# A change to a kernel

A Trainium2 kernel in raw Bass. Each change is traced through the code before it is run; then its result is given, and at the end why.

## The inputs

From the reference program:

~~~python
D_MODEL = 1024
BATCH = 1
SEQ = 256
DEPTH = 2
N_MIXERS = 2
N_HEADS = 16
HEAD_DIM = D_MODEL // N_HEADS
BLOCK_Q = 128
POOL_WINDOWS = (2, 4, 8, 16)
N_POOL_GROUPS = len(POOL_WINDOWS)
POOL_GROUP = D_MODEL // N_POOL_GROUPS
D_FF = 2816
PLE_DIM = 256
EPS = 1e-6
N_MIXERS_2 = 3
HEAD_DIM_2 = 64
N_HEADS_2 = D_MODEL // HEAD_DIM_2
D_FF_2 = 4 * D_MODEL
ROPE_THETA = 10000.0
NORM_EPS = 1e-6
NEG_INF = -1e30
NSA_KV_GROUPS = 4
NSA_CMP_LEN = 32
NSA_CMP_STRIDE = 16
NSA_CMP_HIDDEN = 4 * HEAD_DIM_2
NSA_SEL_LEN = 64
NSA_TOP_N = 16
NSA_WINDOW = 512
NSA_SEL_QBLOCK = 32
NSA_FORCE_BONUS = 1000.0
FOX_QBLOCK = 128
SWA_KV_HEADS = 2
SWA_WINDOW = 128
BAND_QBLOCK = 128
N_LAYERS_A = len(range(0, DEPTH, N_MIXERS_2))
N_LAYERS_B = len(range(1, DEPTH, N_MIXERS_2))
N_LAYERS_C = len(range(2, DEPTH, N_MIXERS_2))
_drawn_inputs = setup_inputs
def setup_inputs(seed=0):
    out = dict(first_inputs(seed))
    for name, value in second_inputs(seed + 1).items():
        if name != "x":
            out[name + "_2"] = value
    return out
def setup_inputs(seed=0):
    import zlib
    import numpy as np
    out = dict(_drawn_inputs(seed))
    spreads = {}
    factors = {'q_norm': 4.208, 'k_norm': 4.619, 'norm_ple': 5.321}
    for name, (base, spread) in spreads.items():
        noise = np.random.default_rng([zlib.crc32(name.encode()), seed]).standard_normal(out[name].shape)
        drawn = base * np.exp(spread * noise) if base else spread * noise
        out[name] = jnp.asarray(drawn.astype(out[name].dtype))
    for name, factor in factors.items():
        out[name] = (out[name] * factor).astype(out[name].dtype)
    return out
~~~

## The kernel

This version passes the check below. Parts that the changes do not touch are left out, as marked.

~~~python
from contextlib import ExitStack
import numpy as np
import concourse.bass as bass
from concourse import mybir
P = 128
TOKENS, DM = 256, 1024
TT = TOKENS // P
KC = DM // P
HEADS, DH = 16, 64
PAIRS = HEADS // 2
SLOT_HEAD = (0, 2, 1, 3)
GROUPS = 4
# ... lines 13 to 17 left out
HID = 4 * 256 + 8
# ... lines 19 to 21 left out
NCMP = (TOKENS - CMP_LEN) // CMP_STRIDE + 1
NWIN = GROUPS * NCMP
# ... lines 24 to 26 left out
QSCALE = DH ** -0.5
# ... lines 28 to 54 left out
QT, KT = 6144, 8192
# ... lines 56 to 58 left out
NSA_WIN = 3072
NSA_K, NSA_V = NSA_WIN, NSA_WIN + 960
NSA_DUP = 9216
TABLE = 4992
GATES = 5888
# ... lines 64 to 77 left out
        self.sem = ctx.enter_context(nc.semaphore(name))
        self.free = free
        self.seen = {}
    def due(self, who, step=1, turn=None):
        v = self.seen.get(who, 0 if who == "pe" else self.free) + step
        self.seen[who] = v
        if turn is not None:
            v = v + turn.i * turn.each[self]
        return self.sem, v
# ... lines 87 to 89 left out
def network_kernel(nc, stream, x_in, consts_in, cols_in, p_in, count_in, table_in, out):
# ... lines 91 to 101 left out
    with ctx:
# ... lines 103 to 108 left out
        hid_hi, hid_lo = sb("hid_hi", HID, f32r), sb("hid_lo", HID, f32r)
# ... lines 110 to 119 left out
        def at(off, n):
            return arena[:, off:off + n]
        def f(ap):
            return ap.bitcast(f32)
        NST = [(sil[:, 0:1024], at(ACT_AT, 512)), (at(QT, 1024), spare[:, 0:512])]
        LOGS = at(0, 1024), at(1024, 512)
        LOGW = [(at(1536, 1024), at(2560, 512)), (at(3072, 1024), at(ACT_AT + 512, 512)),
                (at(KT + 512, 1024), at(QT + 1024, 512)), (at(QT + 1536, 1024), at(KT + 1536, 512))]
# ... lines 128 to 130 left out
        QS = [sil[:, 0:512], sil[:, 512:1024]]
        GATES_T, HIDC = at(NSA_TURNED + 768, TOKENS), at(NSA_WIN + 256, 2 * CMP_HID)
        HIDK, HIDV = at(NSA_WIN + 768, 256), at(ACT_AT, 1024)
        CMP_V = at(NSA_WIN + 896, 1024)
# ... lines 135 to 142 left out
        def cmp_turned(thread):
            return at(NSA_WIN + thread * 256, 256)
# ... lines 145 to 148 left out
        FORGET, PICK = hid_hi[:, 512:512 + TOKENS], hid_hi[:, 768:768 + HEADS]
# ... lines 150 to 188 left out
        hi_done, lo_done, unit_used = S("hi_done"), S("lo_done"), S("unit_used")
# ... lines 190 to 206 left out
        t_full, tA_done, tB_done = S("t_full"), S("tA_done"), S("tB_done")
        coef_ready, pA_ready, pB_ready = S("coef_ready"), S("pA_ready"), S("pB_ready")
        zeros_ready = S("zeros_ready")
        cos_done, rot_full, rope_done, dup_full, dup_act, taken, nsa_v = (
            S("cos_done"), S("rot_full"), S("rope_done"), S("dup_full"), S("dup_act"), S("taken"), S("nsa_v"))
        gate_exp, gates_turned, hid_exp, masks_ready = S("gate_exp"), S("gates_turned"), S("hid_exp"), S("masks_ready")
        gatesT_ready, hidT_full, hidcV_ready, hid_cmp = S("gatesT_ready"), S("hidT_full"), S("hidcV_ready"), S("hid_cmp")
        gates_ready, win_tmp, win_hi, win_ready = S("gates_ready"), S("win_tmp"), S("win_hi"), S("win_ready")
        hidc_ready, cmp_full, cmp_kv = S("hidc_ready"), S("cmp_full"), S("cmp_kv")
# ... lines 216 to 247 left out
        def _(pe):
# ... lines 249 to 355 left out
            def down(u, h, first, last, t=None):
                unit_ready(u, t)
                pe.wait_ge(*hid_split.due(me, turn=t))
                for b in range(4):
                    for c in range(HC):
                        for m in (2 * b, 2 * b + 1):
                            mm = tile3(half(4, m), u, c * DM + m * P, chunk(hid_hi, h + c), chunk(hid_lo, h + c),
# ... lines 363 to 367 left out
            def down_rows(u, h, first, last, t=None, free=None):
                unit_ready(u, t)
                pe.wait_ge(*hid_split.due(me, turn=t))
                for b in range(4):
                    if free and b == 2:
                        pe.wait_ge(*free)
                    for c in range(HC):
                        a = c * DM + b // 2 * 512
                        mm = three(out_bank(b), lhs(hid_hi, h + c, b % 2), lhs(hid_lo, h + c, b % 2), unit_cols(w_hi, u, a, 512),
# ... lines 377 to 433 left out
            def stick(s, u0):
# ... lines 435 to 456 left out
                def scores(g):
                    if g:
                        pe.wait_ge(*z_used.due(me))
                    for s in range(HG):
                        h = HG * g + SLOT_HEAD[s]
                        nc.tensor.matmul(A(0, s, 0, 256), head(KT, h, 0, P), head(QT, h), start=True, stop=True)
                        if s == 2:
                            pe.wait_ge(*even_done.due(me))
                        mm = nc.tensor.matmul(bank(2, s * P, P), head(KT, h, P, P), head(QT, h, P, P), start=True, stop=True)
                        if s == 1:
                            mm.then_inc(even_done.sem, 1)
                    mm.then_inc(z_full.sem, 1)
# ... lines 469 to 478 left out
                def weighted(g):
                    pe.wait_ge(*w_ready.due(me))
                    wA, wB = LOGW[g]
                    for s in range(HG):
                        j = SLOT_HEAD[s]
                        h = HG * g + j
                        r, o = DH * (h % 2), (6 + g % 2) * 512 + (j // 2) * TOKENS
                        v0, v1 = at(QKV + 4096 + h * DH, DH), at(QKV + 4096 + DM + h * DH, DH)
                        nc.tensor.matmul(ps[r:r + DH, o:o + 256], v0, wA[:, s * 256:(s + 1) * 256], start=True, stop=False, skip_group_check=True)
                        mm = nc.tensor.matmul(ps[r:r + DH, o + P:o + 256], v1, wB[:, s * P:(s + 1) * P], start=False, stop=True, skip_group_check=True)
                    mm.then_inc(hT_full.sem, 1)
                def second_half():
                    pe.wait_ge(*tr_dve.due(me, 2))
                scores(0)
                second_half()
                columns([u0 + 10, u0 + 11], mid={2: lambda: scores(1), 5: lambda: scores(2)}, own=6)
                after(0)
                scores(3)
# ... lines 497 to 499 left out
                for n in range(GROUPS):
                    weighted(n)
# ... lines 502 to 505 left out
            def fox(s, u0):
                heads_before = hT_ready.seen[me] + KC
                def unit(i, mid={}):
# ... lines 509 to 512 left out
                    elif i > 3:
                        g, part = divmod(i - 4, 3)
                        if part < 2:
                            pe.wait_ge(qk_taken.sem, 2 * g + part + 1)
# ... lines 517 to 544 left out
                def scores(g):
# ... lines 546 to 553 left out
                    for s in range(HG):
                        h = HG * g + SLOT_HEAD[s]
                        nc.tensor.matmul(A(0, s, 0, 256), head(QT, h, P, P), head(KT, h, 0, 256), start=False, stop=True, skip_group_check=True)
                        if s == 2:
                            pe.wait_ge(*even_done.due(me))
                        mm = nc.tensor.matmul(bank(2, s * P, P), head(QT, h, 0, P), head(KT, h, 0, P), start=False, stop=True, skip_group_check=True)
# ... lines 560 to 562 left out
                def transposed(g):
                    pe.wait_ge(*pB_ready.due(me))
                    pe.wait_ge(*pA_ready.due(me))
                    for s in range(HG):
                        sA, sB = at(s * 256, 256), at(1024 + s * P, P)
                        nc.tensor.transpose(A(0, s, 0, P), sB, ident)
                        nc.tensor.transpose(A(0, s, P, P), sA[:, 0:P], ident)
                        mm = nc.tensor.transpose(bank(2, s * P, P), sA[:, P:256], ident)
                    mm.then_inc(t_full.sem, 1)
                def weighted(g):
                    pe.wait_ge(*tA_done.due(me))
# ... lines 574 to 588 left out
                def output(u):
                    for k in range(KC):
                        if k % 2 == 0:
                            pe.wait_ge(hT_ready.sem, heads_before + k // 2 + 1)
                        project_rows(u, k, heads_chunk(hid_hi, hT_hi, k), heads_chunk(hid_lo, hT_lo, k),
                                     {3: {3: lambda: transposed(3)}, 4: {2: lambda: weighted(3)}}.get(k, {}))
                logits_and_first()
                unit(1, {2: lambda: sums(s), 6: lambda: spread(7)})
                unit(2, {7: forget_columns})
                unit(3, {1: lambda: scores(0)})
                unit(4)
                unit(5, {4: lambda: transposed(0), 6: lambda: weighted(0), 7: lambda: scores(1)})
                unit(6)
                unit(7)
                unit(8, {2: lambda: transposed(1), 4: lambda: weighted(1), 5: lambda: scores(2)})
                unit(9)
                unit(10)
                unit(11, {0: lambda: transposed(2), 2: lambda: weighted(2), 3: lambda: scores(3)})
# ... lines 607 to 615 left out
            def nsa(s, u0):
                heads_before = hT_ready.seen[me] + KC
                def q_of(h, a):
                    return arena[rows_of(h), QT + (h // (2 * HG) * HG + h % HG) * TOKENS + a:][:, 0:P]
# ... lines 620 to 623 left out
                def unit(i, b, mid={}):
                    u = u0 + i
                    unit_ready(u)
                    for k in range(KC):
                        if k in mid:
                            mid[k]()
                        for m in range(2):
                            mm = tile3(half(b, m), u, (2 * k + m) * P, chunk(hT_hi, k), chunk(hT_lo, k), k == 0 and m == 0, k == KC - 1)
                    mm.then_inc(unit_used.sem, 1)
                def values(i, b, mid={}):
                    u = u0 + i
                    unit_ready(u)
                    for k in range(KC):
                        if k in mid:
                            mid[k]()
                        for m in range(2):
                            mm = three(half(b, m), lhs(hT_hi, k, m), lhs(hT_lo, k, m), unit_cols(w_hi, u, k * 256, 256),
                                       unit_cols(w_lo, u, k * 256, 256), k == 0 and m == 0, k == KC - 1)
                    mm.then_inc(unit_used.sem, 1)
                def compress_weights(i, b, kv, mid={}):
                    pe.wait_ge(*win_ready.due(me))
                    for j in range(CMP_LEN // 2):
                        if j in mid:
                            mid[j]()
                        u, w = u0 + i + j // 8, j * NWIN
                        if j % 8 == 0:
                            unit_ready(u)
                        a = (j % 8) * CMP_HID
                        mm = three(bank(b, 0, CMP_HID), hid_hi[:, w:w + P], hid_lo[:, w:w + P], unit_cols(w_hi, u, a, CMP_HID),
                                   unit_cols(w_lo, u, a, CMP_HID), j == 0, j == CMP_LEN // 2 - 1)
                        if j % 8 == 7:
                            mm.then_inc(unit_used.sem, 1)
                def rot(n, b):
                    pe.wait_ge(taken.sem, {1: 1, 2: 3, 3: 4, 4: 5, 5: 6, 6: 7, 7: 8}[n])
                    nc.tensor.matmul(bank(b), table("swap"), QS[(n - 1) % 2], start=True, stop=True).then_inc(rot_full.sem, 1)
                def first_rot():
                    pe.wait_ge(row_in.sem, 64)
                    rot(1, 0)
# ... lines 662 to 670 left out
                def duplicate_keys():
                    pe.wait_ge(rope_done.sem, 1)
# ... lines 673 to 679 left out
                def scores(n):
                    thread, g, br, pair = nsa_job(n)
                    a = 2 * thread
                    pe.wait_ge(rope_done.sem, {0: 3, 1: 4, 2: 5, 3: 5, 4: 5, 5: 6, 6: 6}.get(n // 2, 7))
# ... lines 684 to 700 left out
                def transposed(n):
                    thread, g, br, pair = nsa_job(n)
                    a = 2 * thread
                    eA, eB = exps(n)
                    pe.wait_ge(*pB_ready.due(me))
                    if br == "cmp":
                        for qt in range(TT):
                            mm = nc.tensor.transpose(bank(a, 256 + qt * P, P), eA[:, qt * P:(qt + 1) * P], ident)
                    else:
                        pe.wait_ge(*pA_ready.due(me))
                        for r in range(2):
                            nc.tensor.transpose(bank(a, r * 256, P), eB[:, r * P:(r + 1) * P], ident)
                            nc.tensor.transpose(bank(a, r * 256 + P, P), eA[:, r * 256:r * 256 + P], ident)
                            mm = nc.tensor.transpose(bank(a + 1, r * P, P), eA[:, r * 256 + P:(r + 1) * 256], ident)
                    mm.then_inc(t_full.sem, 1)
                def weighted(n):
                    thread, g, br, pair = nsa_job(n)
                    step = 2 * (n // 10) + pair
                    pe.wait_ge(*tA_done.due(me))
                    pe.wait_ge(*tB_done.due(me))
                    pe.wait_ge(nsa_v.sem, 1 if br == "slc" else 2)
                    if step:
                        pe.wait_ge(hT_ready.sem, heads_before + step)
                    else:
                        pe.wait_ge(rope_done.sem, 4)
# ... lines 726 to 732 left out
                def weighted_cmp(first, pair):
                    for thread in range(2):
                        g = first + thread
                        mm = nc.tensor.matmul(bank(7, thread * TOKENS, TOKENS), CMP_V[:, g * 256 + pair * P:g * 256 + (pair + 1) * P], cmp_turned(thread),
                                              start=False, stop=True, skip_group_check=True)
                    mm.then_inc(hT_full.sem, 1)
                def turn_hidden():
                    pe.wait_ge(*hidc_ready.due(me, 2))
                    for kv in range(2):
                        for fc in range(2):
                            mm = nc.tensor.transpose(bank(5, kv * 128 + fc * 64, NWIN), HIDC[0:NWIN, kv * CMP_HID + fc * P:kv * CMP_HID + (fc + 1) * P], ident[0:NWIN, 0:NWIN])
                    mm.then_inc(hidT_full.sem, 1)
                def compress():
# ... lines 746 to 756 left out
                def piece(k, b):
                    pe.wait_ge(hT_ready.sem, heads_before + k // 4 * 2 + k % 2 + 1)
                    if (k, b) == (0, 0):
                        pe.wait_ge(rope_done.sem, 7)
# ... lines 761 to 768 left out
                        mm.then_inc(unit_used.sem, 2)
                    elif k == KC - 1:
                        mm.then_inc(acc_full.sem, 1)
                def steady(n, fill=()):
                    transposed(n)
                    for k, b in fill:
                        piece(k, b)
# ... lines 776 to 784 stand in the diff
                    if k == 6:
                        sums(s)
                    pe.wait_ge(*hT_ready.due(me))
                    for j in range(2):
                        for m in range(2):
                            mm = tile3(half(j, m), u0 + j, (2 * k + m) * P, chunk(hT_hi, k), chunk(hT_lo, k), k == 0 and m == 0, k == KC - 1)
                        if k == KC - 1:
                            mm.then_inc(unit_used.sem, 1)
                unit(2, 2, {2: lambda: spread(7)})
                unit(3, 3, {3: first_rot, 5: duplicate_values, 7: lambda: rot(2, 2)})
                unit_ready(u0 + 4)
                for k in range(KC):
                    mm = tile3(half(6, 0), u0 + 4, k * P, chunk(hT_hi, k), chunk(hT_lo, k), k == 0, k == KC - 1)
                mm.then_inc(unit_used.sem, 1)
                pe.wait_ge(rstd_read.sem, rstd_reads(s))
                unit(5, 7, {0: lambda: rot(3, 3), 2: duplicate_keys, 5: turn_gates, 6: lambda: scores(0), 7: lambda: scores(1)})
# ... lines 801 to 822 stand in the diff
                steady(9, ((2, 2),))
                weighted_cmp(0, 1)
                steady(10, ((1, 0), (1, 1)))
                steady(11, ((1, 2),))
                steady(12, ((3, 0), (3, 1)))
# ... lines 828 to 835 stand in the diff
                steady(18, ((6, 0), (6, 1)))
                steady(19, ((6, 2),))
                weighted_cmp(2, 1)
                hT_ready.due(me, GROUPS)
                for k in (5, 7):
                    for b in range(3):
# ... lines 842 to 844 left out
            def pool(s, u0):
# ... lines 846 to 853 left out
                for c in range(KC):
# ... lines 855 to 857 left out
                    for tt in range(TT):
                        rhs = unit_cols(w_hi, ub, (tt * 4 + c // 2) * TOKENS, TOKENS)
                        dst = bank(c // 2, (c % 2) * TOKENS, TOKENS)
                        nc.tensor.matmul(dst, pool_u(hid_hi, hT_hi, c // 4, tt, c % 4 * P, P), rhs, start=tt == 0, stop=False, skip_group_check=True)
# ... lines 862 to 868 left out
                for g in range(4):
                    pe.wait_ge(*hT_ready.due(me))
                    for m in (2 * g, 2 * g + 1):
                        for c in range(2):
                            mm = tile3(half(4, m), ug, (g * 2 + c) * 256 + (m % 2) * P, pooled_chunk(hid_hi, hT_hi, g, c), pooled_chunk(hid_lo, hT_lo, g, c),
                                       c == 0 and m % 2 == 0, c == 1)
                    mm.then_inc((acc_full if g < 3 else unit_used).sem, 1)
            def ple(s, u0):
# ... lines 877 to 881 left out
                for m in range(KC):
                    for c in range(2):
                        mm = tile3(half(4, m), u0 + 4, c * DM + m * P, chunk(hid_hi, c), chunk(hid_lo, c),
# ... lines 885 to 892 left out
        def _(act):
            me = "act"
            def split_to(n, t=None):
                n = min(n, units_total)
                while split[me] < n:
                    u = split[me]
                    split[me] += 1
                    more = t.i * t.units if t else 0
                    act.wait_ge(raw_in[u % RAW].sem, 16 * (u // RAW + 1) + (t.i * (16 * t.units // RAW) if t else 0))
                    if u >= RING:
                        act.wait_ge(unit_used.sem, u - RING + 1 + more)
                    r = u % RAW
                    nc.scalar.activation(unit_cols(w_hi, u, 0, UNIT), raw[:, r * UNIT:(r + 1) * UNIT], ACT.Copy).then_inc(hi_done.sem, 1)
# ... lines 906 to 908 left out
            def prepare(s):
                if s and stages[s - 1][0] == "ple":
                    act.wait_ge(unit_used.sem, starts[s] - 1)
                for b in range(4):
# ... lines 913 to 915 left out
                    for c in (2 * b, 2 * b + 1):
                        if s > 0:
                            act.wait_ge(*x_ready.due(me))
                        nc.scalar.activation(chunk(hT_hi, c), xs(c), ACT.Copy, scale=C("gains", s * KC + c, 1)).then_inc(hT_hi_done.sem, 1)
                    nc.scalar.activation(at(SQUARES + b * 512, 512), xs(2 * b, 2), ACT.Square).then_inc(squares_ready.sem, 1)
            def norm_rows(end, ahead):
# ... lines 922 to 929 left out
                for b in (0, 2):
                    nc.scalar.activation(rows_of_out(b), out_bank(b), ACT.Copy, scale=rstd[:, 0:1]).then_inc(copied_act.sem, 1)
            def ffn(s, u0):
                def one(j, u, t=None):
# ... lines 934 to 943 left out
                    nc.scalar.activation(chunk(hid_hi, HC if last else 0, HC), at(ACT_AT, 512), ACT.Copy).then_inc(hid_hi_done.sem, 1)
# ... lines 945 to 957 left out
            def mlp(s, u0):
                def one(j, used, ahead, t=None, free=None):
# ... lines 960 to 966 left out
                    nc.scalar.activation(chunk(hid_hi, j % 2 * HC, HC), at(ACT_AT, 512), ACT.Copy).then_inc(hid_hi_done.sem, 1)
# ... lines 968 to 980 left out
            def evacuate(dst, parts=1, own=None):
# ... lines 982 to 984 left out
                nc.scalar.activation(dst, src if parts == 1 else src.rearrange("p (s d) -> p s d", s=parts), ACT.Copy, scale=rstd[:, 0:1]).then_inc(proj_free[0].sem, 1)
            def transposed_high(n):
                act.wait_ge(*hT_full.due(me))
                nc.scalar.activation(chunk(hT_hi, 2 * n, 2), bank(6 + n % 2), ACT.Copy).then_inc(hT_hi_done.sem, 1)
            def stick(s, u0):
                act.wait_ge(rstd_ready.sem, norm_of[s] + 1)
                for i in range(2):
                    for b, off in enumerate((0, DM)):
# ... lines 993 to 995 left out
                        if b == 1:
                            for half in range(2):
                                act.wait_ge(*qk_full.due(me))
                                nc.scalar.activation(at(i * DM + QT + half * 512, 512), bank(6 + half), ACT.Copy, scale=q_gain8).then_inc(tr_act.sem, 1)
# ... lines 1000 to 1009 left out
                def copy(n):
                    act.wait_ge(*z_full.due(me))
                    nc.scalar.activation(LOGW[n][0], ps[:, 0:1024], ACT.Copy)
                    nc.scalar.activation(LOGW[n][1], bank(2), ACT.Copy).then_inc(z_used.sem, 1)
# ... lines 1014 to 1045 left out
            def fox(s, u0):
# ... lines 1047 to 1052 left out
                nc.scalar.activation(PICK, K("pick"), ACT.Copy)
                act.wait_ge(*c_ready.due(me))
                nc.scalar.activation(FORGET, MINUS_C, ACT.Copy).then_inc(forget_hi.sem, 1)
                def values(g):
                    act.wait_ge(unit_used.sem, u0 + 4 + 3 * g)
                    for tok in range(TT):
                        ins = nc.scalar.activation(at(QKV + 4096 + tok * DM + g * 256, 256), bank(4 + (3 * g + 2) % 4, tok * 256, 256), ACT.Copy, scale=rstd[:, tok:tok + 1])
                    ins.then_inc(v_taken.sem, 1)
# ... lines 1061 to 1068 left out
                def copy_transposed():
                    act.wait_ge(*t_full.due(me))
                    nc.scalar.activation(at(3072, 1024), ps[:, 0:1024], ACT.Copy).then_inc(tA_done.sem, 1)
                def heads_high(g):
                    if g != 1:
                        act.wait_ge(*hT_full.due(me))
                    nc.scalar.activation(heads_chunk(hid_hi, hT_hi, 2 * g, 2), HEADS_1 if g == 1 else bank(3), ACT.Copy).then_inc(hT_hi_done.sem, 1)
                def heads_aside():
                    act.wait_ge(*hT_full.due(me))
                    nc.scalar.activation(HEADS_1, bank(3), ACT.Copy).then_inc(aside_done.sem, 1)
                    act.wait_ge(*aside_done.due(me))
                split_to(u0 + 9)
                values(0)
# ... lines 1082 to 1085 left out
                values(1)
                heads_high(0)
# ... lines 1088 to 1091 left out
                values(2)
# ... lines 1093 to 1098 left out
                values(3)
                heads_high(1)
                heads_high(2)
# ... lines 1102 to 1104 left out
                heads_high(3)
            def nsa(s, u0):
                def copy_duplicates(kv):
                    for b in range(2):
                        act.wait_ge(*dup_full.due(me))
                        src = bank(4 + b).rearrange("p (g t) -> p g t", g=2)
                        dst = at(NSA_DUP + kv * 1024 + b * 512, 512).rearrange("p (g t) -> p g t", g=2)
                        nc.scalar.activation(dst[0:DH], src[0:DH], ACT.Copy)
                        nc.scalar.activation(dst[DH:P, :, 0:TOKENS - 1], src[DH:P, :, 1:TOKENS], ACT.Copy).then_inc(dup_act.sem, 1)
                def windows_high(kv):
                    act.wait_ge(*win_tmp.due(me))
                    nc.scalar.activation(hid_hi[:, 0:NWIN * 16], at(NSA_WIN + kv * 16 * NWIN, NWIN * 16), ACT.Copy).then_inc(win_hi.sem, 1)
                def values(branch, used, b):
                    act.wait_ge(unit_used.sem, used)
                    for tok in range(TT):
                        ins = nc.scalar.activation(at(NSA_KV + branch * 512 + tok * 256, 256), bank(b, tok * 256, 256), ACT.Copy, scale=rstd[:, tok:tok + 1])
                    ins.then_inc(nsa_v.sem, 1)
# ... lines 1122 to 1135 left out
                def copy_turned(n):
                    thread, g, br, pair = nsa_job(n)
                    act.wait_ge(*t_full.due(me))
                    if br == "cmp":
                        nc.scalar.activation(cmp_turned(thread), bank(2 * thread, 256, 256), ACT.Copy).then_inc(tA_done.sem, 1)
                    else:
                        nc.scalar.activation(turned_of(n)[0], bank(2 * thread), ACT.Copy).then_inc(tA_done.sem, 1)
                def heads_high(q):
                    act.wait_ge(*hT_full.due(me))
                    if q == 0:
# ... lines 1146 to 1152 stand in the diff
                    act.wait_ge(*hidT_full.due(me))
                    for fc in range(2):
                        ins = nc.scalar.activation(HIDK[:, fc * P:(fc + 1) * P].rearrange("p (g c) -> p g c", g=GROUPS)[:, :, 0:NCMP],
                                                   bank(5, fc * 64, NWIN).rearrange("p (g c) -> p g c", g=GROUPS), ACT.Copy)
                    ins.then_inc(hid_cmp.sem, 1)
                nc.scalar.activation(IDENT_M, ident, ACT.Copy)
                nc.scalar.activation(MASK_M, K("mask", P, P), ACT.Copy).then_inc(masks_ready.sem, 1)
                nc.scalar.preload_act_table(ACT.Exp)
                split_to(u0 + 7)
                copy_duplicates(1)
                act.wait_ge(*scaled.due(me))
                nc.scalar.activation(GATES_T[0:48], GATES_T[0:48], ACT.Exp, scale=-1.0).then_inc(gate_exp.sem, 1)
                split_to(u0 + 8)
                win_tmp.due(me)
                copy_duplicates(0)
                split_to(u0 + 9)
# ... lines 1169 to 1192 stand in the diff
                exponentials(5)
# ... lines 1194 to 1201 stand in the diff
                    copy_turned(n)
                    if n not in (6, 16) and n + 1 < NSA_JOBS:
# ... lines 1204 to 1211 stand in the diff
                for b in range(2):
                    b0 = 2 * (blocks_done[me] % 3)
                    blocks_done[me] += 1
                    act.wait_ge(*proj_full.due(me))
                    for tok in range(TT):
                        if b or tok:
                            act.wait_ge(unit_used.sem, u0 + 2 * b + 2)
                        nc.scalar.activation(pool_u(hid_hi, hT_hi, b, tok, 0, 512), bank(b0 + tok), ACT.Copy, scale=rstd[:, tok:tok + 1]).then_inc(u_hi_done.sem, 1)
                    if b == 0:
                        split_to(u0 + 8)
                for g in range(4):
                    act.wait_ge(*pooled.due(me))
                    nc.scalar.activation(pooled_chunk(hid_hi, hT_hi, g, 0, 2), at(2048 + g * 512, 512), ACT.Copy).then_inc(hT_hi_done.sem, 1)
# ... lines 1225 to 1234 left out
            nc.scalar.activation(q_gain8, C("q_gain"), ACT.Copy, scale=QSCALE).then_inc(proj_free[0].sem, 3)
            for s, ((kind, n), u0) in enumerate(zip(stages, starts)):
                if kind == "ple":
                    act.wait_ge(*row_in.due(me, 16))
                    act.wait_ge(unit_used.sem, u0 - 1)
                    nc.scalar.activation(chunk(hid_hi, 0, 2), at(9216, 512), ACT.Copy).then_inc(p_hi_done.sem, 1)
                prepare(s)
                if s == 0:
                    act.wait_ge(const_in.sem, 16)
                    nc.scalar.activation(hid_hi[:, HID - 8:HID], ident[:, 0:8], ACT.Copy)
# ... lines 1245 to 1255 left out
        def _(dve):
            me = "dve"
            def split_to(n, t=None):
                n = min(n, units_total)
                while split[me] < n:
                    u = split[me]
                    split[me] += 1
                    dve.wait_ge(hi_done.sem, u + 1 + (t.i * t.units if t else 0))
                    r = u % RAW
                    nc.vector.tensor_tensor(unit_cols(w_lo, u, 0, UNIT), raw[:, r * UNIT:(r + 1) * UNIT], f(unit_cols(w_hi, u, 0, UNIT)),
                                            ALU.subtract).then_inc(lo_done.sem, 1)
# ... lines 1267 to 1294 left out
            def ffn(s, u0):
                second = at(ACT_AT + 512, 512)
                def one(j, u, t=None):
# ... lines 1298 to 1313 left out
                    nc.vector.tensor_tensor(chunk(hid_lo, h, HC), at(ACT_AT, 512), f(chunk(hid_hi, h, HC)), ALU.subtract).then_inc(hid_split.sem, 1)
# ... lines 1315 to 1332 left out
            def mlp(s, u0):
                second = at(ACT_AT + 512, 512)
                def one(j, ahead, t=None):
# ... lines 1336 to 1344 left out
                    nc.vector.tensor_tensor(chunk(hid_lo, h, HC), at(ACT_AT, 512), f(chunk(hid_hi, h, HC)), ALU.subtract).then_inc(hid_split.sem, 1)
# ... lines 1346 to 1488 left out
            def fox(s, u0):
                def columns_taken(i):
                    g, part = divmod(i, 3)
                    dve.wait_ge(unit_used.sem, u0 + 2 + i)
                    times_rstd(at((QT, KT)[part] + g * 512, 512), bank(4 + i % 4 if i else 1), None if part else QSCALE).then_inc(qk_taken.sem, 1)
# ... lines 1494 to 1502 left out
                def weights():
                    dve.wait_ge(*p_done.due(me))
                    nc.vector.reciprocal(coefs[:, 0:TT * HG], rsum[:, 0:TT * HG]).then_inc(coef_ready.sem, 1)
                    dve.wait_ge(*coef_ready.due(me))
                    B = at(1024, 512).rearrange("p (o a k) -> p o a k", o=2, a=2)
                    nc.vector.tensor_tensor(B, B, slots(coefs[:, 0:HG]).broadcast_to((P, 2, 2, P)), ALU.mult).then_inc(pB_ready.sem, 1)
                def copy_transposed():
                    dve.wait_ge(*t_full.due(me))
                    nc.vector.tensor_copy(at(ACT_AT, 512), bank(2)).then_inc(tB_done.sem, 1)
                def heads_low(g):
                    dve.wait_ge(*hT_hi_done.due(me))
                    nc.vector.tensor_tensor(heads_chunk(hid_lo, hT_lo, 2 * g, 2), HEADS_1 if g == 1 else bank(3), f(heads_chunk(hid_hi, hT_hi, 2 * g, 2)), ALU.subtract).then_inc(hT_ready.sem, 1)
# ... lines 1515 to 1536 left out
                weights()
# ... lines 1538 to 1540 left out
                heads_low(0)
# ... lines 1542 to 1544 left out
                weights()
# ... lines 1546 to 1551 left out
                weights()
# ... lines 1553 to 1556 left out
                heads_low(1)
                heads_low(2)
                split_to(u0 + 18)
                weights()
                copy_transposed()
                heads_low(3)
            def nsa(s, u0):
                gates = at(GATES, 96).rearrange("p (t h x) -> p t h x", t=TT, x=3)
                cmp_rows = TT * HG
                def take(used, b, dst, scale=None):
                    dve.wait_ge(unit_used.sem, used)
                    times_rstd(dst, bank(b), scale).then_inc(taken.sem, 1)
                def rope(n, b, dst):
                    dve.wait_ge(*rot_full.due(me))
                    dve.wait_ge(*cos_done.due(me))
                    q = QS[(n - 1) % 2]
                    x = q.rearrange("p (c t) -> p c t", c=2)
                    step(nc.vector.tensor_tensor(x, bank(b).rearrange("p (c t) -> p c t", c=2),
                                                 table("sin").unsqueeze(1).broadcast_to((P, 2, TOKENS)), ALU.mult))
                    nc.vector.tensor_tensor(dst, dst, q, ALU.add).then_inc(rope_done.sem, 1)
                def windows(kv):
                    dve.wait_ge(*dup_act.due(me, 2))
                    hf = CMP_LEN // 2
                    pos = C("cmp_pos", kv * hf, hf).unsqueeze(2).unsqueeze(3).broadcast_to((P, hf, GROUPS, NCMP))
                    src = at(NSA_DUP + kv * 1024, 1024).rearrange("p (g b j) -> p j g b", g=GROUPS, j=CMP_STRIDE)[:, 0:CMP_STRIDE:2]
                    dst = at(NSA_WIN + kv * 16 * NWIN, 16 * NWIN).rearrange("p (j g b) -> p j g b", j=hf, g=GROUPS)
# ... lines 1583 to 1585 left out
                def low_windows(kv):
                    dve.wait_ge(*win_hi.due(me))
                    nc.vector.tensor_tensor(hid_lo[:, 0:NWIN * 16], at(NSA_WIN + kv * NWIN * 16, NWIN * 16), f(hid_hi[:, 0:NWIN * 16]), ALU.subtract).then_inc(win_ready.sem, 1)
                def maxima(n):
                    thread, g, br, pair = nsa_job(n)
                    a, c = 2 * thread, 4 * thread
                    dve.wait_ge(*s_full.due(me))
                    if br == "cmp":
                        S = exps(n)[0][:, 0:256]
                        m3 = K("cmp_mask").rearrange("p (t c) -> p t c", t=TT)
                        step(nc.vector.tensor_tensor(S.rearrange("p (t h c) -> p t h c", t=TT, h=HG), bank(a, 0, 256).rearrange("p (t h c) -> p t h c", t=TT, h=HG),
                                                     m3.unsqueeze(2).broadcast_to((P, TT, HG, CPAD)), ALU.add))
                        m, rows = nmax[:, 8:16], S.rearrange("p (a d) -> p a d", a=cmp_rows)
                        step(nc.vector.tensor_reduce(m, rows, AX.X, ALU.max, negate=True))
                        nc.vector.tensor_tensor(rows, rows, m.unsqueeze(2).broadcast_to((P, cmp_rows, CPAD)), ALU.add).then_inc(max_ready.sem, 1)
                        return
                    nc.vector.tensor_reduce(nmax[:, c:c + 2], bank(a + 1, 0, 256).rearrange("p (h k) -> p h k", h=2), AX.X, ALU.max, negate=True)
                    nc.vector.tensor_reduce(nmax[:, c + 2:c + 4], bank(a).rearrange("p (h k) -> p h k", h=2), AX.X, ALU.max, negate=True).then_inc(max_ready.sem, 1)
                def weights(n):
# ... lines 1605 to 1610 left out
                    if br == "cmp":
# ... lines 1612 to 1616 left out
                        step(nc.vector.tensor_tensor(c3, c3, gates[:, :, HG * g:HG * (g + 1), 0], ALU.mult))
# ... lines 1618 to 1624 left out
                    nc.vector.tensor_tensor(c3, c3, gates[:, :, h:h + 2, 1 if br == "slc" else 2], ALU.mult).then_inc(coef_ready.sem, 1)
# ... lines 1626 to 1628 left out
                def copy_turned(n):
                    dve.wait_ge(*t_full.due(me))
                    if nsa_job(n)[2] != "cmp":
                        nc.vector.tensor_copy(turned_of(n)[1], bank(2 * nsa_job(n)[0] + 1, 0, 256)).then_inc(tB_done.sem, 1)
                def heads_low(q):
                    dve.wait_ge(*hT_hi_done.due(me))
                    nc.vector.tensor_tensor(pair_of_chunks(hT_lo, q), bank(7).rearrange("p (a t) -> p a t", a=2), f(pair_of_chunks(hT_hi, q)), ALU.subtract).then_inc(hT_ready.sem, 1)
# ... lines 1636 to 1639 left out
                def hidden(kv):
                    dve.wait_ge(*hid_exp.due(me))
                    e = HIDC[0:NWIN, kv * CMP_HID:(kv + 1) * CMP_HID]
                    step(nc.vector.tensor_scalar(e, e, 1.0, None, ALU.add))
                    step(nc.vector.reciprocal(e, e))
                    nc.vector.tensor_tensor(e, e, bank(5, 0, CMP_HID)[0:NWIN], ALU.mult).then_inc(hidc_ready.sem, 1)
                def hidden_values():
                    dve.wait_ge(*hid_cmp.due(me))
                    dve.wait_ge(*zeros_ready.due(me, 2))
                    for fc in range(2):
                        dst = HIDV[:, fc * 512:(fc + 1) * 512].rearrange("p (g r c) -> p g r c", g=GROUPS, r=HG)
                        ins = nc.vector.tensor_copy(dst[:, :, :, 0:NCMP], bank(5, 128 + fc * 64, NWIN).rearrange("p (g c) -> p g c", g=GROUPS).unsqueeze(2).broadcast_to((P, GROUPS, HG, NCMP)))
                    ins.then_inc(hidcV_ready.sem, 1)
                def compressed():
                    dve.wait_ge(*cmp_full.due(me))
                    nc.vector.tensor_copy(at(CMP_K, P), bank(5, 0, P))
                    by_head = bank(5, P, 256).rearrange("p (g d) -> p g d", g=GROUPS).unsqueeze(2).broadcast_to((P, GROUPS, HG, DH))
                    nc.vector.tensor_tensor(CMP_V.rearrange("p (g h d) -> p g h d", g=GROUPS, h=HG), by_head,
                                            K("head_block").unsqueeze(1).unsqueeze(3).broadcast_to((P, GROUPS, HG, DH)), ALU.mult).then_inc(cmp_kv.sem, 1)
# ... lines 1659 to 1661 left out
                take(u0 + 1, 0, QS[0])
                take(u0 + 2, 1, at(NSA_V, 512))
                take(u0 + 3, 2, QS[1])
                split_to(u0 + 6)
                dve.wait_ge(row_in.sem, 64)
                rope(1, 0, at(NSA_K, 512))
                split_to(u0 + 7)
                rope(2, 2, at(KT, 512))
                dve.wait_ge(rope_done.sem, 1)
                take(u0 + 4, 3, QS[0], QSCALE)
                windows(1)
                dve.wait_ge(unit_used.sem, u0 + 5)
                nc.vector.tensor_tensor(GATES_T[0:48], bank(6, 0, TOKENS)[0:48], R[0:48], ALU.mult).then_inc(scaled.sem, 1)
                rope(3, 3, at(QT, 512))
                gates_down()
                split_to(u0 + 8)
# ... lines 1678 to 1731 stand in the diff
                    copy_turned(n)
                    if n + 1 < NSA_JOBS:
# ... lines 1734 to 1741 stand in the diff
                proj_full.due(me, 2)
                dve.wait_ge(rstd_ready.sem, norm_of[s] + 1)
                for b in range(2):
                    b0 = 2 * (blocks_done[me] % 3)
                    blocks_done[me] += 1
                    for tok in range(TT):
                        dve.wait_ge(*u_hi_done.due(me))
                        nc.vector.scalar_tensor_tensor(pool_u(hid_lo, hT_lo, b, tok, 0, 512), bank(b0 + tok), rstd[:, tok:tok + 1],
                                                       f(pool_u(hid_hi, hT_hi, b, tok, 0, 512)), ALU.mult, ALU.subtract).then_inc(proj_free[tok].sem, 1)
# ... lines 1751 to 1761 left out
                for b in range(4):
                    dve.wait_ge(*hT_hi_done.due(me))
                    nc.vector.tensor_tensor(pooled_chunk(hid_lo, hT_lo, b, 0, 2), at(2048 + b * 512, 512), f(pooled_chunk(hid_hi, hT_hi, b, 0, 2)),
# ... lines 1765 to 1786 left out
            for s, ((kind, n), u0, nxt) in enumerate(zip(stages, starts, stages[1:] + [("", 0)])):
                split_to(u0 + (5 if kind in ("stick", "pool") else 3))
                {"ffn": ffn, "mlp": mlp, "stick": stick, "ple": ple, "pool": pool, "nsa": nsa, "fox": fox}[kind](s, u0)
                if nxt[0] == "ple":
                    dve.wait_ge(*p_hi_done.due(me))
                    row_in.due(me, 16)
                    nc.vector.tensor_tensor(chunk(hid_lo, 0, 2), at(9216, 512), f(chunk(hid_hi, 0, 2)), ALU.subtract).then_inc(p_ready.sem, 1)
# ... lines 1794 to 1796 left out
        def _(pool):
# ... lines 1798 to 1820 left out
            def nsa():
                pool.dma_start(at(TABLE, NTABLE), table_in).then_inc(row_in.sem, 16)
                pool.wait_ge(row_in.sem, 64)
                def times_cos(n, done, dst):
                    pool.wait_ge(taken.sem, done)
                    nc.gpsimd.tensor_tensor(dst.rearrange("p (c t) -> p c t", c=2), QS[(n - 1) % 2].rearrange("p (c t) -> p c t", c=2),
# ... lines 1827 to 1836 left out
                times_cos(3, 4, at(QT, 512))
# ... lines 1838 to 1844 left out
                for i in range(3):
                    times_cos(5 + i, 6 + i, at(QT + 512 + i * 512, 512))
# ... lines 1847 to 1977 left out
def kernel(**inputs):
# ... lines 1979 to 1988 left out
            units += as_units(v["w_pool_grp"][0].reshape(4, 2, P, 256).transpose(2, 0, 1, 3).reshape(P, -1))
        units += ffn_units(v["w_ffn2_gu"][i], v["w_ffn2_down"][i])
        units += block_units(v["w_ple_gate"][i], range(2)) + as_units(chunks(v["w_ple_proj"][i]))
    w = v["nsa_w_in_2"][0]
    q, kc, vc, ks, vs, kw, vw = np.split(w[:, :2560], [1024 + 256 * i for i in range(6)], axis=1)
    q = q.reshape(DM, 2, 2, HG, DH).transpose(0, 1, 3, 2, 4).reshape(DM, DM)
# ... lines 1995 to 2001 stand in the diff
    logits = np.concatenate([w[:, 3072:], np.zeros((DM, 32 - HEADS), np.float32)], axis=1)
    units += as_units(chunks(np.concatenate([logits, logits, np.zeros((DM, P - 64), np.float32)], axis=1)))
    for g in range(GROUPS):
        for part in range(3):
            units += as_units(chunks(w[:, part * DM + g * 256:part * DM + (g + 1) * 256]))
    units += out_units(v["fox_w_out_2"][0]) + mlp_units(v["mlp_w_up_2"][1], v["mlp_w_down_2"][1])
    t = np.arange(TOKENS)
    counts = np.stack([np.float32(1) / np.minimum(t + 1, w).astype(np.float32) for w in WINDOWS])
    arrays = {
        "weights": np.stack(units),
# ... lines 2012 to 2024 left out
~~~

## The check

Each version is built for the chip and then run in the instruction-level simulator with its race detector on. The run must end, and the outputs must be finite and agree with the reference within bounds. A version can fail by a data race, a semaphore race, a deadlock, NaN or inf, wrong values, a read of memory that it has not written, or a refusal by the build. The simulator fills memory that was never written with NaN and refuses most reads of bytes that still belong to an earlier tile.

## Change 1, to the kernel above

~~~diff
--- before.py
+++ after.py
@@ -776,9 +776,9 @@
                     weighted(n)
                     if n + 2 < NSA_JOBS:
                         scores(n + 2)
-                def last_of_first(n):
-                    pe.wait_ge(nsa_v.sem, 2)
-                    weighted(n)
+                def next_scores(n):
+                    pe.wait_ge(*tA_done.due(me))
+                    scores(n)
                 for k in range(KC):
                     if k == 0:
                         unit_ready(u0 + 1)
@@ -801,22 +801,20 @@
                 pe.wait_ge(gates_ready.sem, 1)
                 values(6, 6, {2: lambda: rot(4, 7)})
                 pe.wait_ge(dup_act.sem, 4)
-                compress_weights(7, 5, 0, {6: lambda: transposed(0), 10: lambda: (weighted(0), scores(2))})
-                values(9, 4, {0: lambda: transposed(1), 2: lambda: (weighted(1), scores(3))})
+                compress_weights(7, 5, 0, {5: lambda: transposed(0), 13: lambda: (weighted(0), scores(2))})
+                values(9, 4, {0: lambda: transposed(1), 4: lambda: (weighted(1), scores(3))})
+                pe.wait_ge(hidc_ready.sem, 1)
+                compress_weights(10, 5, 1, {3: lambda: transposed(2), 10: lambda: weighted(2), 12: lambda: transposed(3)})
                 pe.wait_ge(nsa_v.sem, 1)
-                unit(10, 6, {1: lambda: transposed(2), 3: lambda: weighted(2), 5: lambda: transposed(3), 7: lambda: weighted(3)})
-                pe.wait_ge(hidc_ready.sem, 1)
-                compress_weights(11, 5, 1, {4: lambda: rot(5, 6)})
+                unit(12, 6, {2: lambda: weighted(3), 6: turn_hidden})
                 pe.wait_ge(nsa_v.sem, 2)
-                unit(13, 4, {4: turn_hidden})
+                unit(13, 4, {1: lambda: rot(5, 6), 4: compress})
                 pe.wait_ge(rope_done.sem, 5)
-                unit(14, 6, {0: compress, 2: lambda: rot(6, 4), 5: lambda: scores(4), 6: lambda: scores(5)})
+                unit(14, 6, {0: lambda: scores(4), 1: lambda: scores(5), 2: lambda: rot(6, 4), 5: lambda: transposed(4), 6: lambda: next_scores(6),
+                             7: lambda: transposed(5)})
+                next_scores(7)
+                weighted_cmp(0, 0)
                 rot(7, 6)
-                for n in (4, 5):
-                    transposed(n)
-                    pe.wait_ge(*tA_done.due(me))
-                    scores(n + 2)
-                weighted_cmp(0, 0)
                 steady(6, ((0, 0), (0, 1)))
                 steady(7, ((0, 2),))
                 steady(8, ((2, 0), (2, 1)))
@@ -828,8 +826,7 @@
                 steady(13, ((3, 2),))
                 for n in (14, 15):
                     transposed(n)
-                    pe.wait_ge(*tA_done.due(me))
-                    scores(n + 2)
+                    next_scores(n + 2)
                 weighted_cmp(2, 0)
                 steady(16, ((4, 0), (4, 1)))
                 steady(17, ((4, 2),))
@@ -1146,7 +1143,7 @@
                         act.wait_ge(unit_used.sem, u0 + 15)
                     nc.scalar.activation(pair_of_chunks(hT_hi, q), bank(7).rearrange("p (a t) -> p a t", a=2), ACT.Copy).then_inc(hT_hi_done.sem, 1)
                 def hidden_exp(kv):
-                    act.wait_ge(unit_used.sem, u0 + 9 + 4 * kv)
+                    act.wait_ge(unit_used.sem, u0 + 9 + 3 * kv)
                     nc.scalar.activation(HIDC[0:NWIN, kv * CMP_HID:(kv + 1) * CMP_HID], bank(5, 0, CMP_HID)[0:NWIN], ACT.Exp, scale=-1.0).then_inc(hid_exp.sem, 1)
                 def hidden_keys():
                     act.wait_ge(*zeros_ready.due(me, 2))
@@ -1169,24 +1166,24 @@
                 windows_high(0)
                 exponentials(0)
                 exponentials(1)
-                split_to(u0 + 10)
+                split_to(u0 + 12)
                 values(0, u0 + 7, 6)
-                split_to(u0 + 11)
+                split_to(u0 + 13)
                 copy_turned(0)
-                split_to(u0 + 12)
+                split_to(u0 + 14)
+                act.wait_ge(unit_used.sem, u0 + 9)
+                nc.scalar.activation(hid_hi[:, 0:NWIN * 16], at(NSA_WIN + 16 * NWIN, NWIN * 16), ACT.Copy).then_inc(win_hi.sem, 1)
                 exponentials(2)
                 copy_turned(1)
                 hidden_exp(0)
+                split_to(u0 + 15)
                 exponentials(3)
-                act.wait_ge(unit_used.sem, u0 + 9)
-                nc.scalar.activation(hid_hi[:, 0:NWIN * 16], at(NSA_WIN + 16 * NWIN, NWIN * 16), ACT.Copy).then_inc(win_hi.sem, 1)
                 values(1, u0 + 10, 4)
-                split_to(u0 + 13)
                 copy_turned(2)
-                split_to(u0 + 14)
+                split_to(u0 + 16)
                 copy_turned(3)
-                split_to(u0 + 16)
                 hidden_exp(1)
+                split_to(u0 + 17)
                 hidden_keys()
                 split_to(u0 + 18)
                 exponentials(4)
@@ -1194,8 +1191,9 @@
                 copy_turned(4)
                 copy_turned(5)
                 exponentials(6)
+                heads_high(0)
                 exponentials(7)
-                heads_high(0)
+                split_to(u0 + 19)
                 for n in range(6, NSA_JOBS):
                     if n in (16,):
                         exponentials(n + 1)
@@ -1204,8 +1202,6 @@
                         exponentials(n + 1)
                     if n in (9, 15, 19):
                         heads_high({9: 1, 15: 2, 19: 3}[n])
-                    if n in (7, 8):
-                        split_to(u0 + 12 + n)
                 split_to(u0 + 21)
             def pool(s, u0):
                 act.wait_ge(rstd_ready.sem, norm_of[s] + 1)
@@ -1678,54 +1674,55 @@
                 windows(0)
                 dve.wait_ge(*gates_turned.due(me))
                 nc.vector.tensor_copy(at(GATES, 96), bank(6, 256, 96)).then_inc(gates_ready.sem, 1)
+                maxima(0)
                 dve.wait_ge(rope_done.sem, 2)
                 take(u0 + 6, 7, QS[1])
-                maxima(0)
                 maxima(1)
+                weights(0)
                 low_windows(0)
                 split_to(u0 + 9)
+                weights(1)
                 rope(4, 7, at(KT + 512, 512))
-                weights(0)
-                weights(1)
                 split_to(u0 + 10)
                 copy_turned(0)
                 split_to(u0 + 11)
                 maxima(2)
                 copy_turned(1)
-                split_to(u0 + 12)
+                low_windows(1)
                 weights(2)
                 hidden(0)
+                split_to(u0 + 12)
                 maxima(3)
-                low_windows(1)
                 copy_turned(2)
                 weights(3)
                 split_to(u0 + 13)
                 copy_turned(3)
-                dve.wait_ge(rope_done.sem, 3)
-                take(u0 + 11, 6, QS[0], QSCALE)
                 split_to(u0 + 14)
-                rope(5, 6, at(QT + 512, 512))
-                split_to(u0 + 16)
                 hidden(1)
                 hidden_values()
+                dve.wait_ge(rope_done.sem, 3)
+                take(u0 + 13, 6, QS[0], QSCALE)
+                split_to(u0 + 15)
+                rope(5, 6, at(QT + 512, 512))
+                compressed()
+                split_to(u0 + 16)
+                maxima(4)
+                maxima(5)
                 dve.wait_ge(rope_done.sem, 4)
                 take(u0 + 14, 4, QS[1], QSCALE)
-                compressed()
+                weights(4)
+                weights(5)
                 rope(6, 4, at(QT + 1024, 512))
                 split_to(u0 + 17)
-                maxima(4)
-                maxima(5)
+                t_full.due(me, 2)
+                maxima(6)
                 dve.wait_ge(rope_done.sem, 5)
                 take(u0 + 15, 6, QS[0], QSCALE)
-                weights(4)
-                weights(5)
+                maxima(7)
+                heads_low(0)
+                weights(6)
                 rope(7, 6, at(QT + 1536, 512))
                 split_to(u0 + 18)
-                t_full.due(me, 2)
-                maxima(6)
-                maxima(7)
-                weights(6)
-                heads_low(0)
                 for n in range(6, NSA_JOBS):
                     if n > 6 and n + 1 < NSA_JOBS:
                         maxima(n + 1)
@@ -1734,8 +1731,6 @@
                         weights(n + 1)
                     if n in (9, 15, 19):
                         heads_low({9: 1, 15: 2, 19: 3}[n])
-                    if n in (7, 8):
-                        split_to(u0 + 12 + n)
                 split_to(u0 + 21)
             def pool(s, u0):
                 mean_square(7)
@@ -1995,7 +1990,7 @@
     qs = [q[:, 256 * i:256 * (i + 1)] for i in range(4)]
     gates = np.concatenate([w[:, 2560:], np.zeros((DM, P - 3 * HEADS), np.float32)], axis=1)
     w1 = v["nsa_cmp_w1_2"][0]
-    for part in (kc, vc, ks, qs[0], gates, kw, vs, w1[0], vw, qs[1], w1[1], qs[2], qs[3]):
+    for part in (kc, vc, ks, qs[0], gates, kw, vs, w1[0], vw, w1[1], qs[1], qs[2], qs[3]):
         units += as_units(chunks(part))
     units += out_units(v["nsa_w_out_2"][0]) + mlp_units(v["mlp_w_up_2"][0], v["mlp_w_down_2"][0])
     w = v["fox_w_in_2"][0]
~~~

### Trace

1. The diff, hunk by hunk.
 - PE helper: `last_of_first` is replaced by `next_scores` (`tA_done` wait, then `scores`).
 - PE first half: jobs 0..3, `compress_weights(10, 5, 1)`, `unit(12, 6)`, `unit(13, 4)` and `unit(14, 6)` are rearranged, with `rot`, `turn_hidden`, `compress`, `scores` and `transposed` at new mid points. Banks 0-7; `hidc_ready`, `nsa_v`, `rope_done`, `taken`.
 - PE jobs 14, 15: the same wait and scores through the helper.
 - ACT `hidden_exp`: `u0 + 9 + 3 * kv`.
 - ACT sequence: `split_to` values, the second window copy and `values(1)` are reordered.
 - ACT late: `heads_high(0)` goes before `exponentials(7)`, `split_to(u0 + 19)` is added, and the loop's `split_to(u0 + 12 + n)` is removed.
 - DVE sequence: reordered; takes now wait u0+13, u0+14, u0+15.
 - DVE loop: `if n in (7, 8): split_to(u0 + 12 + n)` is removed.
 - Host: `w1[1]` goes before `qs[1]`.

2. Unit numbers. Each 1024x256 part is one unit, gates take one, each `w1` takes two (16 steps of 256 columns, 8 per unit). New order: kc 0, vc 1, ks 2, qs0 3, gates 4, kw 5, vs 6, w1[0] 7-8, vw 9, w1[1] 10-11, qs1 12, qs2 13, qs3 14. The PE calls use 7, 9, 10, 12, 13, 14, which match. `out_units` follows at 15..18.

3. Does each reader wait for the right unit? `hidden_exp(1)` waits u0+12, reached when unit 11 is done. `take(u0 + 13, 6, ...)` waits for unit 12, in bank 6; u0+14 is unit 13 in bank 4; u0+15 is unit 14 in bank 6. `values(1, u0 + 10, 4)` follows unit 9. These agree.

4. Bank reuse. Unit 12 overwrites bank 6 after `nsa_v` 1; unit 13 overwrites bank 4 after `nsa_v` 2; unit 14 overwrites bank 6 after `rope_done` 5, which follows `rope(5, 6)`. The second compression overwrites bank 5 after `hidc_ready` 1, and `turn_hidden` waits for 2. `rot(5)`, `rot(6)`, `rot(7)` wait for taken 6, 7, 8, matching the take order. Bank reuse is closed.

5. Score banks. `scores(2)` and `scores(3)` follow `weighted(0)` and `weighted(1)`, which wait for both copies. `scores(4)` and `scores(5)` come in unit 14, after `weighted(2)` and `weighted(3)`. `next_scores(6)` takes `tA_done` 5 after `transposed(4)`; `next_scores(7)` takes 6 after `transposed(5)`. Compressed jobs add nothing to `tB_done`, and the DVE skips their `t_full` with `t_full.due(me, 2)`. Counts agree.

6. Arena reuse. HIDC spans NSA_WIN+256..768, inside the first windows (0..960). `hidden_exp(0)` waits u0+9, after the compression that needed `low_windows(0)`. The second windows' high half overwrites `hid_hi` after u0+9 too. CMP_V (896..1920) overlaps HIDK and the second windows, but `compressed()` waits `cmp_full`. `cmp_turned(1)` overlaps HIDC; its writer follows `hidden_keys`, which waits `hidT_full`. Closed.

7. Can ACT stall on the weight ring? `split_to(u0 + 13)` stands before `copy_turned(0)`, and `weighted(0)` sits at step 13 of units 7-8, so `unit_used` is only u0+8 there. Unit 12 needs u0+13-RING, hence RING of at least 5. RING is left out, but the old loop did `split_to(u0 + 20)` at n = 8. ACT's `copy_turned(9)` came after it, so PE could not pass `steady(9)`. Chunk 1 was then unread and `unit_used` was u0+15. So RING is at least 5, and the wait is met.

8. Raw buffers: ACT's `split_to(u0 + 14)` precedes the copy that `low_windows(1)` needs, with the DVE having split through unit 10. If a raw slot refills after the DVE split, three slots are needed. RAW and the refill are left out; this stays undecided.

9. Middle of the chain. `turn_hidden` needs `hidden(1)`, which follows DVE `split_to(u0 + 14)`; ACT had split 14 earlier. `rot(5, 6)` needs taken 6, which follows `hidden_values`, fed by ACT `hidden_keys` after `turn_hidden` at k=6 of unit 12. `compress` then feeds `compressed()`, and unit 14 is ready after DVE `split_to(u0 + 15)`. No cycle here.

10. Before the loop. The DVE does `maxima(6)`, take, `maxima(7)`, `heads_low(0)`. ACT does `exponentials(6)`, `heads_high(0)`, `exponentials(7)`. `heads_high(0)` needs `weighted_cmp(0, 0)`, after `next_scores(7)`, and waits u0+15. No cycle here either.

11. Which splits remain for the output units? ACT: `split_to(u0 + 18)`, then the new `split_to(u0 + 19)`, covering unit 18. DVE: `split_to(u0 + 18)` before the loop, covering through unit 17. The removed loop lines gave 19 at n = 7 and 20 at n = 8. The loop's printed lines now hold only `maxima`, `copy_turned`, `weights` and `heads_low`; the next DVE split is `split_to(u0 + 21)` after n = 19. So the low half of unit 18 is written only after the loop.

12. When does PE want unit 18? Chunks 0, 2, 1, 3 use units 15 and 16; chunk 4 (`steady(16)`, `steady(17)`) uses unit 17, which is ready. `steady(18, ((6, 0), (6, 1)))` calls `piece(6, 0)`, where chunk 6 would belong to unit 15 + 3 = 18 if each unit held two consecutive chunks. The body of `piece` and `out_units` are left out; a layout pairing 4 with 6 and 5 with 7 would postpone unit 18 past the loop, but nothing printed shows one.

13. Following that: `piece(6, 0)` runs after `transposed(18)` and before `weighted(18)` and all of `steady(19)`. It waits for the low half of unit 18. The DVE finishes `copy_turned(18)`, can finish `weights(19)`, then stands in `copy_turned(19)` at `dve.wait_ge(*t_full.due(me))`. That increment comes from `transposed(19)`, behind `piece(6, 0)` on PE. The DVE cannot get to `split_to(u0 + 21)`. PE waits for DVE and DVE for PE, whatever the timing. ACT's split 19 does not help, since `lo_done` comes from the DVE alone.

14. Weighing. Banks, unit numbers and arena reuse close; the raw-slot count is only possible trouble. The certain one, given the plain chunk order, is the missing DVE split of unit 18 inside the loop: a hang at `piece(6, 0)`. The forecast is a deadlock; the doubt is the unseen chunk-to-unit map.

Verdict before the run: it deadlocks (chance of passing: 13 in 100).

### Result

The version deadlocked.

~~~text
DeadlockException: Deadlock detected!
simulate(): machine quiescent with 37 timeline(s) still parked — deadlock:
  core 0 I-11489: parked on SemWait { wait: SyncWait { sync_type: semaphore, id: 162, ant_name: Some("s_full"), wait_mode: sem_ge_imm, wait_value: Some(20), wait_reg: None }, receive_overhead_ns: 7 }
  core 0 I-12360: parked on SemWait { wait: SyncWait { sync_type: semaphore, id: 169, ant_name: Some("coef_ready"), wait_mode: sem_ge_imm, wait_value: Some(16), wait_reg: None }, receive_overhead_ns: 35 }
[cut]
~~~

## Trying a fix

Step 11 found it: the DVE never splits unit 18 inside the loop. `s_full` 20 is `maxima(19)`, so PE stops before `scores(19)`, likely at `piece(4, 2)`, earlier than step 13 placed it; `coef_ready` 16 likely awaits `weights(19)`. The message is cut. The DVE must split unit 18 before the loop.

~~~diff
--- before.py
+++ after.py
@@ -1723,5 +1723,5 @@
                 weights(6)
                 rope(7, 6, at(QT + 1536, 512))
-                split_to(u0 + 18)
+                split_to(u0 + 19)
                 for n in range(6, NSA_JOBS):
                     if n > 6 and n + 1 < NSA_JOBS:
~~~

The DVE now writes the low half of unit 18 before the loop's trip n = 6, ahead of every output piece. Its `hi_done` wait is met by ACT's `split_to(u0 + 19)`, which needs only `maxima(7)` and `weighted_cmp(0, 0)`, both ahead of it. With RING at least 5, the slot needs no later use than unit 13. The remaining risk is a race or a wrong value that the hang hid in the rearranged first half. A pass is likelier than not. Chance of passing: 80 in 100.

The patched version passed the check.

The run confirms that the missing DVE split caused the hang; the patched version was not run on a chip. The patch cures it, giving up only the later placement: `copy_turned(6)` now queues behind the split. A split in trip 7 would do too, so the try's "must split unit 18 before the loop" is too strict. "ahead of every output piece" is false: `piece(0, 0)` waits for `rope_done` 7, posted before the split. "needs only" omits `raw_in` and `unit_used` waits. That PE stopped at `piece(4, 2)` is inferred: the bodies of `piece` and `out_units`, which decide it, are left out.

## Why change 1 failed

The rule comes from the code: the low half of unit u0+18 is made only by the DVE `split_to`, and no PE wait for that unit may precede work that the DVE needs in order to reach it. Before the change, trip n = 7 of the DVE loop supplied that half. The cycle follows from program order and needs no particular timing, so a chip should hang too; that was not run.

The trace in hindsight. The forecast was right. Step 11 decided it.

Step 13 is false on the place: "can finish `weights(19)`, then stands in `copy_turned(19)`". The DVE likely stood in `maxima(19)`, so PE had not reached `piece(6, 0)`, and step 14's "a hang at `piece(6, 0)`" is false on the place in the same way.

Step 12's "chunk 4 (`steady(16)`, `steady(17)`) uses unit 17, which is ready" rested on the unseen `piece` and `out_units`. The stop in `steady(17)` goes against it, since the patched version adds only the earlier split of unit 18.

The patched version settles step 8's raw-slot doubt and step 7's RING doubt for the simulator: it keeps both orders.

To carry over. When a change moves weight splits out of a loop, compare the last unit covered on each splitting engine with the units PE wants inside that loop; extending ACT's `split_to` without the DVE's leaves the low half missing until the DVE's next split.
